# A change to a kernel

A Trainium2 kernel in raw Bass for eight cores. Each change is traced through the code before it is run; then its result is given, and at the end why.

## The inputs

From the reference program:

~~~python
D_MODEL = 1024
BATCH = 8
SEQ = 4096
DEPTH = 1
N_META = 16
SWA_HEADS = 8
SWA_KV_HEADS = 2
SWA_HEAD_DIM = 64
SWA_WIDTH = SWA_HEADS * SWA_HEAD_DIM
SWA_KV_WIDTH = SWA_KV_HEADS * SWA_HEAD_DIM
WINDOW = 128
GLA_HEADS = 4
GLA_WIDTH = D_MODEL - SWA_WIDTH
GLA_V_DIM = GLA_WIDTH // GLA_HEADS
GLA_K_DIM = GLA_V_DIM // 2
GLA_K_WIDTH = GLA_HEADS * GLA_K_DIM
GLA_GATE_RANK = 16
GLA_TAU = 16.0
GLA_CHUNK = 64
D_FF = ((8 * D_MODEL + 3 * 256 - 1) // (3 * 256)) * 256
LN_EPS = 1e-5
RMS_EPS = 1e-6
ALPHA = (2.0 * DEPTH) ** 0.25
BETA = (8.0 * DEPTH) ** -0.25
IN_SPLITS = (SWA_WIDTH, SWA_KV_WIDTH, SWA_KV_WIDTH,
             GLA_K_WIDTH, GLA_K_WIDTH, GLA_WIDTH,
             GLA_WIDTH, GLA_GATE_RANK)
D_IN = int(sum(IN_SPLITS))
NEG_INF = -1e30
def setup_inputs(seed: int = 0) -> dict:
    key = jax.random.key(seed)
    ks = jax.random.split(key, 20)
    f32 = jnp.float32
    nrm = lambda k, shape, s: jax.random.normal(k, shape, dtype=f32) * s
    col_scale = np.ones((D_IN,), dtype=np.float32)
    off = np.concatenate([[0], np.cumsum(IN_SPLITS)])
    col_scale[off[2]:off[3]] = BETA
    col_scale[off[5]:off[6]] = BETA
    return {
        "x": nrm(ks[0], (BATCH, SEQ, D_MODEL), 1.0),
        "meta_tokens": nrm(ks[1], (N_META, D_MODEL), 1.0),
        "ln_in_g": 1.0 + nrm(ks[2], (D_MODEL,), 0.02),
        "ln_in_b": nrm(ks[3], (D_MODEL,), 0.02),
        "w_in": nrm(ks[4], (DEPTH, D_MODEL, D_IN), D_MODEL ** -0.5) * jnp.asarray(col_scale),
        "b_in": nrm(ks[5], (DEPTH, D_IN), 0.02),
        "w_gate_lr2": nrm(ks[6], (DEPTH, GLA_GATE_RANK, GLA_K_WIDTH), GLA_GATE_RANK ** -0.5),
        "b_gate_lr2": nrm(ks[7], (DEPTH, GLA_K_WIDTH), 0.1),
        "attn_sinks": nrm(ks[8], (DEPTH, SWA_HEADS), 0.5),
        "gla_norm_g": 1.0 + nrm(ks[9], (DEPTH, GLA_V_DIM), 0.02),
        "w_out": nrm(ks[10], (DEPTH, D_MODEL, D_MODEL), BETA * D_MODEL ** -0.5),
        "ln1_g": 1.0 + nrm(ks[11], (DEPTH, D_MODEL), 0.02),
        "ln1_b": nrm(ks[12], (DEPTH, D_MODEL), 0.02),
        "w_ffn_gate": nrm(ks[13], (DEPTH, D_MODEL, D_FF), D_MODEL ** -0.5),
        "w_ffn_up": nrm(ks[14], (DEPTH, D_MODEL, D_FF), D_MODEL ** -0.5),
        "w_ffn_down": nrm(ks[15], (DEPTH, D_FF, D_MODEL), BETA * D_FF ** -0.5),
        "ln2_g": 1.0 + nrm(ks[16], (DEPTH, D_MODEL), 0.02),
        "ln2_b": nrm(ks[17], (DEPTH, D_MODEL), 0.02),
    }
~~~

## The kernel

This version passes the check below. Parts that the changes do not touch are left out, as marked.

~~~python
import numpy as np
from contextlib import ExitStack
import ml_dtypes
import concourse.bass as bass
import concourse.mybir as mybir
from concourse.bass_utils import run_bass_kernel_spmd
F32 = mybir.dt.float32
BF16 = mybir.dt.bfloat16
AF = mybir.ActivationFunctionType
ALU = mybir.AluOpType
D = 1024
NM = 16
DFF = 2816
NFC = DFF // 128
ALPHA = 2.0 ** 0.25
LN_EPS = 1e-5
RMS_EPS = 1e-6
TB = 512
LN8 = float(np.log(0.125))
NS = 5
NWI, NWD = 9, 11
C_TRI, C_Q, C_K, C_QG, C_KG, C_GLR, C_GN, C_SINK, C_NH, C_EPS = 0, 128, 136, 138, 140, 142, 143, 144, 152, 156
NC32 = 160
B_ID, B_CUR, B_PREV, B_ONE, B_ONEM = 0, 128, 256, 384, 448
NC16 = 512
V_GLA, V_SWA, V_R = 0, 512, 640
def host_consts():
    bf = ml_dtypes.bfloat16
    j = np.arange(128)[:, None]
    i = np.arange(128)[None, :]
    c = {}
    c16 = np.zeros((128, NC16), np.float32)
# ... lines 33 to 43 left out
    for h in range(8):
        qrows[0, h, :] = slopes[h]
        qrows[1, h, :] = -slopes[h] * np.tile(a, TB // 128)
# ... lines 47 to 50 left out
    kb[0, :, :] = np.tile(a, 5)[None, :]
    kb[2, :, :] = (np.arange(640) // 128)[None, :]
    c["kbrows"] = kb.astype(bf)
    km = np.ones((4, 2, 32, 16), np.float32)
    km[0] = (np.arange(16) - 16.0)[None, None, :]
    km[2] = (1.0 - 4.0 * (np.arange(32) // 4))[None, :, None]
    c["kmrows"] = km.astype(bf)
    return c
def front_steps(b):
    s = [(("k", b, 0), 1.8), (("vs", b, 0), 2.0), (("gl", b, 0), 1.8), (("q", b, 0), 1.8), (("q", b, 1), 1.8)]
    s += [(("lg", b, 0), 1.0), (("lg", b, 1), 1.0), (("sp", b, 0), 0.0), (("q", b, 2), 1.8), (("q", b, 3), 1.8)]
    s += [(("cu", b, 0), 1.0), (("cu", b, 1), 1.0)]
    s += [(("qg", b, 0), 1.8), (("qg", b, 1), 1.8), (("kg", b, 0), 1.8), (("kg", b, 1), 1.8)]
    s += [(("vg", b, 0), 3.6), (("vg", b, 1), 3.6), (("rg", b, 0), 3.6), (("rg", b, 1), 3.6)]
    return s
def tile_steps(b, j):
    half = ("half", 0, 0)
    s = [("sc", b, 2 * j), half, half, ("mk", b, 2 * j), ("kt", b, j), ("am", b, j), half]
    s += [("ot", b, j - 1)] if j > 0 else []
    s += [half, ("pv", b, 2 * j), half]
    s += [("op", b, j - 1), ("n1", b, j - 1)] if j > 0 else []
    s += [("sc", b, 2 * j + 1), half, ("mk", b, 2 * j + 1), ("o", b, j), half]
    s += [("m1", b, j - 1)] if j > 0 else []
    s += [half, ("og", b, j), ("pv", b, 2 * j + 1), half]
    return s
def end_steps(b, nblk, dn):
    nxt = b + 1 < nblk
    d = [[dn[n]] if dn else [] for n in range(22)]
    n0 = lambda kind, j: [(kind, b + 1, j)] if nxt else []
    s = [("c1", b, 0), ("c1", b, 1), ("ot", b, 3)] + d[0] + d[1] + [("op", b, 3), ("n1", b, 3)] + d[2]
    s += d[3] + [("t1", b, 0)] + d[4] + [("m1", b, 3), ("c1", b, 2)] + d[5] + [("t1", b, 1)] + n0("ln", 0) + d[6] + d[7]
    s += [("c1", b, 3), ("t1", b, 2)] + n0("m0", 0) + d[8] + n0("c0", 0) + d[9] + d[10] + [("t1", b, 3)] + n0("t0", 0) + d[11] + n0("ln", 1)
    s += d[12] + n0("m0", 1) + d[13] + n0("c0", 1) + n0("ln", 2) + d[14] + n0("t0", 1)
    s += d[15] + n0("m0", 2) + n0("ln", 3) + d[16] + n0("c0", 2) + d[17] + n0("m0", 3) + d[18] + n0("t0", 2)
    s += d[19] + n0("c0", 3) + d[20] + d[21] + n0("t0", 3)
    return s
def first_order(nblk):
    casts = [("cf", 0, i) for i in range(NFC + NWD)]
    e = lambda *kinds: [(k[:2], 0, int(k[2:])) for k in kinds]
    n0 = lambda kind, j: [(kind, 1, j)] if nblk > 1 else []
    order = [("set", 0, 0)] + e("ln0", "ln1", "m00", "c00", "ln2", "m01", "t00", "c01", "ln3", "m02", "t01", "c02", "ml0", "m03",
                                "t02", "lo0", "c03", "t03")
    steps = [("xl", 1, j) for j in range(4)] if nblk > 1 else []
    steps += [step for step, _ in front_steps(0)][:12]
    steps += e("sc0", "qg0", "mk0", "sc1", "qg1", "mk1", "pv0", "sc2", "kg0", "mk2", "pv1", "sc3", "kg1", "mk3", "pv2", "sc4", "vg0")
    steps += e("mk4", "pv3", "sc5", "vg1", "mk5", "pv4") + n0("ln", 0) + e("sc6", "rg0", "mk6", "pv5") + n0("m0", 0)
    steps += e("sc7", "kt0", "am0", "rg1", "mk7", "pv6") + [("o", 0, 0)]
    steps += e("kt1", "am1", "og0", "pv7", "ot0") + [("o", 0, 1)] + e("kt2", "am2", "og1", "op0", "n10", "ot1") + [("o", 0, 2)]
    steps += e("kt3", "am3", "og2", "m10", "op1", "c10", "n11", "ot2") + [("o", 0, 3)] + e("og3", "m11", "op2", "t10", "c11", "n12")
    steps += e("ot3", "m12", "op3", "t11", "c12", "n13", "t12", "m13", "c13", "t13")
    for n, step in enumerate(steps):
        order.append(step)
        if n >= 20 and n % 4 == 0:
            order += casts[:1]
            casts = casts[1:]
    return order, casts
def spread(order, casts):
    out, n, need = [], 0, {("gu", i): ("cf", 0, i) for i in range(NFC)}
    need.update({("wd", i): ("cf", 0, NFC + i) for i in range(NWD)})
    for step in order:
        kind, b, i = step
        if kind in ("gg", "gp", "dn"):
            c = need[CHUNK[kind](i)]
            while c in casts:
                out.append(casts.pop(0))
        out.append(step)
        n += 1 if n or kind == "gg" else 0
        if casts and n and n % 4 == 0:
            out.append(casts.pop(0))
    return out
def step_order(nblk):
    order, casts = first_order(nblk)
    for b in range(nblk):
        if b == 1:
            order = spread(order, casts)
        halves = [(kind, b, f) for f in range(NFC) for kind in ("gg", "gp")]
        dn = [("dn", b, i) for i in range(22)]
        norms = [(kind, b - 1, j) for j in range(4) for kind in ("n2", "m2")] if b > 0 else []
        if b + 1 == nblk:
            for n, step in enumerate(halves + dn):
                order += [step] + (norms[:1] if n % 3 == 2 else [])
                norms = norms[1:] if n % 3 == 2 else norms
            for j in range(4):
                order += [("dt", b, j)] + [(kind, b, j) for kind in ("n2", "m2")]
            continue
        early = 6
        if b == 0:
            for j in range(4):
                order += [("ln", 1, j)] if j > 0 else []
                order += [halves.pop(0)]
                order += ([("m0", 1, j)] if j > 0 else []) + [("c0", 1, j), halves.pop(0), ("t0", 1, j)]
            early = 0
        else:
            order += [halves.pop(0), halves.pop(0)]
        front = front_steps(b + 1)
        total, at, most = sum(w for _, w in front), 0.0, early
        for n, (step, w) in enumerate(front):
            order.append(step)
            at += w
            order += norms[:1]
            norms = norms[1:]
            while early > max(0.0, most - most * at / total):
                order.append(halves.pop(0))
                early -= 1
        order += [("xl", b + 2, j) for j in range(4)] if b + 2 < nblk else []
        for j in range(4):
            for step in tile_steps(b + 1, j):
                order.append(halves.pop(0) if step[0] == "half" else step)
        order += halves + end_steps(b + 1, nblk, dn)
    return order if nblk > 1 else spread(order, casts)
CHUNK = {"k": lambda i: ("wi", 0), "vs": lambda i: ("wi", 0), "q": lambda i: ("wi", 1 + i // 2), "qg": lambda i: ("wi", 3),
         "kg": lambda i: ("wi", 4), "vg": lambda i: ("wi", 5 + i), "rg": lambda i: ("wi", 7 + i), "gg": lambda i: ("gu", i),
         "gp": lambda i: ("gu", i),
         "dn": lambda i: ("wd", i // 2)}
NBANK = {"lo": 1, "k": 1, "vs": 1, "gl": 1, "lg": 1, "cu": 1, "q": 1, "qg": 1, "kg": 1, "vg": 2, "rg": 2, "kt": 1, "am": 1,
         "o": 2, "ot": 1, "op": 2, "t0": 1, "t1": 1, "sc": 3, "pv": 1}
NBANK_META = {"k": 1, "vs": 1, "gl": 1, "lg": 1, "cu": 1, "kg": 2, "vg": 1, "rg": 1}
def weight_plan(order):
    number, chunks, last = {}, [], []
    for step in order:
        kind, b, i = step
        if kind in CHUNK:
            key = (b,) + CHUNK[kind](i)
            if key[0] == 0 and key[1] == "wi" and key[2] >= 5:
                continue
            if key not in number:
                number[key] = len(chunks)
                chunks.append(key)
                last.append(step)
            last[number[key]] = step
    return number, chunks, last
def bank_plan(order):
    banks, n = {}, 0
    for step in order:
        kind, b, i = step
        k = NBANK.get(kind, 0)
        if kind in NBANK_META and b == 0 and (kind not in ("lg", "cu", "kg") or i == 1) and (kind != "rg" or i == 0):
            k += NBANK_META[kind]
        banks[step] = [(n + m) % 4 for m in range(k)]
        n += k
    return banks
def numbered(order, kinds):
    return {step: n for n, step in enumerate(s for s in order if s[0] in kinds)}
class Waits:
    def __init__(self, engine):
        self.engine, self.met = engine, {}
    def wait_ge(self, s, v):
        if v > self.met.get(s.name, 0):
            self.engine.wait_ge(s, v)
            self.met[s.name] = v
def build(nblk):
    S = nblk * TB
    nc = bass.Bass("TRN2", target_bir_lowering=False, dynamic_dma_scratch_size=4096)
    di = lambda n, s, d=F32: nc.dram_tensor(n, s, d, kind="ExternalInput").ap()
    x = di("x", [S, D])
    meta = di("meta_tokens", [NM, D])
    lnv = di("lnv", [6, D])
    w_in = di("w_in", [NWI, 128, 2048])
    w_glr = di("w_glr", [128, 128])
    c32 = di("c32", [128, NC32])
# ... lines 211 to 219 left out
    out = nc.dram_tensor("out", [S, D], F32, kind="ExternalOutput").ap()
    wi_s = nc.dram_tensor("wi_s", [NWI, 128, 2048], BF16).ap()
    gu_s = nc.dram_tensor("gu_s", [NFC, 128, 2048], BF16).ap()
    wd_s = nc.dram_tensor("wd_s", [NWD, 128, 2048], BF16).ap()
    order = step_order(nblk)
    wnum, wchunks, wlast = weight_plan(order)
    banks = bank_plan(order)
    lnn = numbered(order, ("ml", "ln", "n1", "n2"))
    htn = numbered(order, ("c0", "c1"))
    for step, n in numbered(order, ("t0", "t1")).items():
        assert htn[("c" + step[0][1],) + step[1:]] == n
    wslot = lambda step: wnum[(step[1],) + CHUNK[step[0]](step[2])]
    tok = lambda b, j: 4 * (b % 3) + j
    with ExitStack() as es:
        sb = lambda n, s, d: es.enter_context(nc.sbuf_tensor(n, s, d))
        WS = [sb(f"WS{i}", [128, 2048], BF16) for i in range(NS)]
        W_OUT = sb("W_OUT", [128, 8, D], BF16)
        WGL = sb("WGL", [128, 8, 16], BF16)
        LNC = sb("LNC", [128, 6, D], F32)
        BTOK = sb("BTOK", [128, 1152], F32)
# ... lines 240 to 242 left out
        TOK = [sb(f"TOK{i}", [128, D], F32) for i in range(12)]
        HB = [sb(f"HB{i}", [128, D], BF16) for i in range(2)]
        HT0 = sb("HT0", [128, 8, TB], BF16)
        HMT = sb("HMT", [128, 8, 16], BF16)
        HT1 = sb("HT1", [128, 8, TB], BF16)
        QST = sb("QST", [128, 8, TB], BF16)
        KST = sb("KST", [128, 2, 640], BF16)
        VS = sb("VS", [128, 5, 2, 65], BF16)
        KMT = sb("KMT", [128, 2, 32, 16], BF16)
        VM = sb("VM", [128, 2, 65], BF16)
        PT = [sb(f"PT{i}", [128, 2, TB], BF16) for i in range(2)]
        PTM = sb("PTM", [128, 2, TB], BF16)
        RDEN = sb("RDEN", [128, 2, 4], F32)
        AT = sb("AT", [128, NFC, TB], BF16)
        SGF = [sb(f"SGF{i}", [128, TB], F32) for i in range(2)]
        GLR = sb("GLR", [32, TB], F32)
        GLRM = sb("GLRM", [32, 16], F32)
        GE = sb("GE", [128, 4, 256], F32)
        G32 = sb("G32", [128, 4, TB], F32)
        EBL = sb("EBL", [128, 2, 2, 4], F32)
        QTZ = sb("QTZ", [128, 4, TB], BF16)
        KTT = sb("KTT", [128, 2, TB], BF16)
        VG = sb("VG", [128, 4, TB], BF16)
        KH = sb("KH", [128, 2, 128], BF16)
        AM = sb("AM", [128, 4, 128], BF16)
        U = sb("U", [128, 2, 128], F32)
        SBF = sb("SBF", [128, 2, 128], BF16)
        OGB = sb("OGB", [128, TB], BF16)
        OSB = sb("OSB", [128, 4, TB], BF16)
        OT = [sb(f"OT{i}", [128, 8, 128], BF16) for i in range(2)]
        SQJ = sb("SQJ", [128, TB], BF16)
        SS = sb("SS", [128, 2, 4], F32)
        LNS = [sb(f"LNS{i}", [128, 16], F32) for i in range(4)]
        PB = [es.enter_context(nc.psum_tensor(f"PB{i}", [128, 512], F32)) for i in range(8)]
        PH = [p[:].bitcast(BF16) for p in PB]
        EB1 = G32[:, 0:2, :]
        EB2 = G32[:, 2:4, :]
        TH = [GE[:, 2 * i:2 * i + 2, :] for i in range(2)]
        WX = [AT[:, 4 * i:4 * i + 4, :].rearrange("p a b -> p (a b)") for i in range(4)]
        WOF = TOK[8:12]
        HM = HT1[:].rearrange("p a b -> p (a b)").bitcast(F32)
        XM = HM[0:16, 0:1024]
        GEM = HM[0:16, 1024:1280]
        EB2M = HM[:, 1280:1312].rearrange("p (k t) -> p k t", k=2)
        KTM = HM[:, 1312:1328].bitcast(BF16).rearrange("p (k t) -> p k t", k=2)
        KHM = HM[0:16, 1328:1456].bitcast(BF16)
        VGM = HM[0:16, 1456:1712].bitcast(BF16)
        IDB = C16[:, B_ID:B_ID + 128]
        TRI = C32[:, C_TRI:C_TRI + 128]
        MCUR = C16[:, B_CUR:B_CUR + 128]
        MPREV = C16[:, B_PREV:B_PREV + 128]
        bias = lambda c, rows=slice(0, 128): C32[rows, c:c + 1]
        sem = lambda n: es.enter_context(nc.semaphore(n))
# ... lines 296 to 300 left out
        m_cast = [sem(f"m_cast{i}") for i in range(6)]
        m_wc = [sem(f"m_wc{i}") for i in range(NWI)]
        m_wb = [sem(f"m_wb{i}") for i in range(NWI)]
        m_meta = sem("m_meta")
        (p_meta, p_ht, p_k, p_vs, p_gl, p_lg, p_cu, p_q, p_qg, p_kg, p_vg, p_rg, p_kt, p_a, p_o, p_u, p_ot, p_op,
         p_sc, p_pv, p_gu, p_dn, p_dt) = (sem(n) for n in (
            "p_meta", "p_ht", "p_k", "p_vs", "p_gl", "p_lg", "p_cu", "p_q", "p_qg", "p_kg", "p_vg", "p_rg", "p_kt", "p_a",
            "p_o", "p_u", "p_ot", "p_op", "p_sc", "p_pv", "p_gu", "p_dn", "p_dt"))
        (a_set, a_meta, a_hb, a_ht, a_kp, a_k, a_glr, a_ge, a_sp, a_cu, a_q, a_tg, a_kh, a_sq, a_ot, a_pt, a_ptm, a_sg) = (
            sem(n) for n in ("a_set", "a_meta", "a_hb", "a_ht", "a_kp", "a_k", "a_glr", "a_ge", "a_sp", "a_cu", "a_q", "a_tg", "a_kh",
                             "a_sq", "a_ot", "a_pt", "a_ptm", "a_sg"))
        (d_set, d_meta, d_ls, d_lv, d_lt, d_lo, d_vp, d_vs, d_qg, d_kg, d_vg, d_r, d_rg, d_am, d_u, d_sbf, d_og, d_rd, d_ost,
         d_h1, d_sg, d_at, d_hr, d_pt) = (sem(n) for n in (
# ... lines 314 to 316 left out
        NDSET = 8
# ... lines 318 to 320 left out
        def _(sp):
            on = Waits(sp)
            def load_weights(n):
                b, name, i = wchunks[n]
                if n >= NS:
                    kind, lb, li = wlast[n - NS]
                    if n < 2 * NS:
                        on.wait_ge(m_wb[n - NS], 16)
                    if kind in ("vs", "kg") and lb == 0:
                        on.wait_ge(p_meta, {"vs": 3, "kg": 8}[kind])
                    elif kind == "vs":
                        on.wait_ge(p_vs, lb + 1)
                    elif kind == "q":
# ... lines 334 to 340 left out
                    elif kind == "rg":
                        on.wait_ge(p_rg, 4 * lb + 2 * li + 2)
                    elif kind == "gp":
                        on.wait_ge(p_gu, 2 * (lb * NFC + li) + 2)
                    elif kind == "dn":
                        on.wait_ge(p_dn, lb * 22 + li + 1)
# ... lines 347 to 354 left out
            for step in order:
                kind, b, i = step
                if kind == "set":
                    sp.dma_start(out=XM, in_=meta).then_inc(m_meta, 16)
                    sp.dma_start(out=C32[:], in_=c32).then_inc(m_c32, 16)
                    sp.dma_start(out=C16[:], in_=c16).then_inc(m_c16, 16)
                    sp.dma_start(out=LNC[:, 0, :], in_=lnv[0].partition_broadcast(128)).then_inc(m_ln0, 16)
                    sp.dma_start(out=LNC[:, 1, :], in_=lnv[1].partition_broadcast(128)).then_inc(m_ln0, 16)
                    for j in range(4):
                        sp.dma_start(out=TOK[j][:], in_=x[j * 128:(j + 1) * 128, :]).then_inc(m_x[j], 16)
                    sp.dma_start(out=WG2[:], in_=wg2).then_inc(m_wg2, 16)
                    sp.dma_start(out=BTOK[:], in_=btok.partition_broadcast(128)).then_inc(m_btok, 16)
                    on.wait_ge(g_set, 3)
                    sp.dma_start(out=QST[64:68, :, :], in_=qrows).then_inc(m_aug, 16)
                    sp.dma_start(out=KST[64:68, :, :], in_=kbrows).then_inc(m_aug, 16)
                    sp.dma_start(out=KMT[64:68, :, :, :], in_=kmrows).then_inc(m_aug, 16)
                elif kind == "xl":
                    s = tok(b, i)
                    if b == 1:
                        on.wait_ge(m_wc[NWI - 1], 16)
                    if b >= 3:
                        on.wait_ge(m_out[s], 16 * (b // 3))
                    if b == 2:
                        on.wait_ge(a_set, 7)
                    t = 4 * b + i
                    sp.dma_start(out=TOK[s][:], in_=x[t * 128:(t + 1) * 128, :]).then_inc(m_x[s], 16)
                elif kind in CHUNK and b == 0 and CHUNK[kind](i) == ("wi", kept):
                    c = kept
                    on.wait_ge(m_wc[c], 16)
                    sp.dma_start(out=wi_s[c], in_=WS[c][:] if c < NS else WX[c - NS]).then_inc(m_wb[c], 16)
                    kept += 1
                    if kept == NWI:
                        for k in range(4, 6):
                            sp.dma_start(out=LNC[:, k, :], in_=lnv[k].partition_broadcast(128)).then_inc(m_ln2, 16)
                elif kind in CHUNK and (b,) + CHUNK[kind](i) in wnum and wslot(step) == loaded:
                    load_weights(loaded)
                    loaded += 1
            for s in range(12):
                on.wait_ge(m_out[s], 16 * ((nblk - 1 - s // 4) // 3 + 1))
        @block.gpsimd
        def _(pool):
            on = Waits(pool)
            def cast(c, o, a):
                if c >= 6:
                    on.wait_ge(m_cast[c % 6], 16 * (c // 6))
                pool.dma_start(out=o, in_=a).then_inc(m_cast[c % 6], 16)
            def cast_in(c):
                pool.dma_start(out=WS[c][:] if c < NS else WX[c - NS], in_=w_in[c]).then_inc(m_wc[c], 16)
            for step in order:
                kind, b, i = step
                T = 4 * b + i
                if kind == "set":
                    pool.memset(QST[64:128, :, :], 0.0).then_inc(g_set, 1)
                    pool.memset(KST[64:128, :, :], 0.0).then_inc(g_set, 1)
                    pool.memset(KMT[64:128, :, :, :], 0.0).then_inc(g_set, 1)
                    on.wait_ge(g_set, 3)
                    on.wait_ge(m_x[1], 16)
                    cast_in(0)
                    pool.dma_start(out=WGL[:].rearrange("p k n -> p (k n)"), in_=w_glr).then_inc(m_wgl, 16)
                elif kind == "pv" and b == 0:
                    on.wait_ge(p_pv, i + 1)
                elif kind == "cf":
                    if i < NFC:
                        cast(i, gu_s[i], w_gu[i])
                    else:
                        cast(i, wd_s[i - NFC], w_fd[i - NFC])
                elif kind in ("ml", "ln", "n1", "n2"):
                    n = lnn[step]
                    L = LNS[n % 4][0:16] if kind == "ml" else LNS[n % 4]
                    on.wait_ge(m_c32, 16)
                    on.wait_ge(d_lv, n + 1)
                    pool.tensor_tensor(out=L[:, 14:15], in0=L[:, 14:15], in1=C32[0:L.shape[0], C_NH:C_NH + 1],
                                       op=ALU.pow).then_inc(g_rs, 1)
                    if kind == "ln" and b == 0:
                        cast_in(2 * i + 1)
                        cast_in(2 * i + 2)
                        if i == 3:
# ... lines 432 to 444 left out
        def _(pe):
            on = Waits(pe)
            freed = {}
            def bank(k, s, v):
                if k in freed:
                    on.wait_ge(*freed[k])
                freed[k] = (s, v)
                return PB[k]
            def weights(step):
                kind, b, i = step
                if (b,) + CHUNK[kind](i) not in wnum:
                    c = CHUNK[kind](i)[1]
                    on.wait_ge(m_wc[c], 16)
                    return WX[c - NS]
                n = wslot(step)
                if n < NS:
                    on.wait_ge(m_wc[n], 16)
                    return WS[n]
                on.wait_ge(m_ws[n % NS], 16 * (n // NS))
                return WS[n % NS]
            def mm_group(o, pairs):
                n = len(pairs)
                for idx, (l, r) in enumerate(pairs):
                    ins = pe.matmul(o, lhsT=l, rhs=r, start=(idx == 0), stop=(idx == n - 1))
                return ins
            for step in order:
                kind, b, i = step
                T = 4 * b + i
                tc = slice(i * 128, (i + 1) * 128)
                bk = banks[step]
                if kind in ("k", "vs", "q", "qg", "kg", "vg", "rg", "gl"):
                    on.wait_ge(a_ht, htn[("c0", b, 3)] + 1)
                if kind == "lo":
                    on.wait_ge(m_c16, 16)
                    on.wait_ge(a_meta, 1)
                    bank(bk[0], a_meta, 2)
                    for kk in range(8):
                        ins = pe.transpose(out=PH[bk[0]][:, kk * 16:(kk + 1) * 16], in_=HB[1][0:16, kk * 128:(kk + 1) * 128],
                                           identity=IDB[0:16, 0:16])
                    ins.then_inc(p_meta, 1)
                elif kind in ("t0", "t1"):
                    n = htn[("c" + kind[1], b, i)]
                    on.wait_ge(m_c16, 16)
                    on.wait_ge(a_hb, n + 1)
                    bank(bk[0], a_ht, n + 1)
                    for kk in range(8):
                        ins = pe.transpose(out=PH[bk[0]][:, kk * 128:(kk + 1) * 128], in_=HB[n % 2][:, kk * 128:(kk + 1) * 128],
                                           identity=IDB)
                    ins.then_inc(p_ht, 1)
                elif kind == "k":
                    W = weights(step)
# ... lines 496 to 501 left out
                elif kind == "vs":
                    W = weights(step)
# ... lines 504 to 519 left out
                elif kind == "lg":
# ... lines 521 to 528 left out
                    if b == 0 and i == 1:
                        on.wait_ge(a_meta, 5)
                        o = bank(bk[1], a_meta, 6)
                        pe.matmul(o[0:16, 0:256], lhsT=GLRM[:, :], rhs=WG2[:, :], start=True, stop=True).then_inc(p_meta, 1)
                elif kind == "cu":
                    on.wait_ge(m_c32, 16)
# ... lines 535 to 547 left out
                elif kind == "q":
                    W = weights(step)
# ... lines 550 to 552 left out
                elif kind in ("qg", "kg"):
                    W = weights(step)
# ... lines 555 to 568 left out
                elif kind in ("vg", "rg"):
                    W = weights(step)
                    for m in range(2):
# ... lines 572 to 577 left out
                        ins.then_inc(p_vg if kind == "vg" else p_rg, 1)
                    if b == 0 and kind == "vg":
                        o = bank(bk[2], d_meta, 3 + i)
                        mm_group(o[0:16, 0:256], [(HMT[:, kk, :], W[:, kk * 256:(kk + 1) * 256]) for kk in range(8)]).then_inc(p_meta, 1)
                    elif b == 0 and i == 0:
                        on.wait_ge(a_meta, 10)
                        on.wait_ge(d_meta, 4)
                        o = bank(bk[2], d_meta, 5)
                        for h in range(4):
                            p, r = h // 2, 64 * (h % 2)
                            ins = pe.matmul(o[r:r + 64, p * 128:(p + 1) * 128], lhsT=KHM[:, p * 128 + r:p * 128 + r + 64],
                                            rhs=VGM[:, h * 128:(h + 1) * 128], start=True, stop=True)
                        ins.then_inc(p_meta, 1)
                elif kind == "kt":
                    on.wait_ge(d_kg, 2 * b + 2)
                    bank(bk[0], a_kh, T + 1)
                    for p in range(2):
                        ins = pe.transpose(out=PH[bk[0]][:, p * 128:(p + 1) * 128], in_=KTT[:, p, tc], identity=IDB)
                    ins.then_inc(p_kt, 1)
                elif kind == "am":
                    on.wait_ge(d_qg, 2 * b + 2)
                    o = bank(bk[0], d_am, T + 1)
                    for p in range(2):
                        ins = pe.matmul(o[:, p * 256:(p + 1) * 256], lhsT=KTT[:, p, tc], rhs=QTZ[:, 2 * p:2 * p + 2, tc],
                                        start=True, stop=True)
                    ins.then_inc(p_a, 1)
                elif kind == "o":
# ... lines 605 to 608 left out
                    for h in range(4):
                        pe.matmul(o[:, h * 128:(h + 1) * 128], lhsT=AM[:, h, :], rhs=VG[:, i, h * 128:(h + 1) * 128],
                                  start=True, stop=False)
                        ins = pe.matmul(o[:, h * 128:(h + 1) * 128], lhsT=QTZ[:, h, tc], rhs=SBF[:, h // 2, :],
                                        start=False, stop=True)
                    ins.then_inc(p_o, 1)
                    on.wait_ge(a_kh, T + 1)
                    o = bank(bk[1], d_u, T + 1)
                    for h in range(4):
                        p, r = h // 2, 64 * (h % 2)
                        ins = pe.matmul(o[r:r + 64, p * 128:(p + 1) * 128], lhsT=KH[:, p, r:r + 64],
                                        rhs=VG[:, i, h * 128:(h + 1) * 128], start=True, stop=True)
                    ins.then_inc(p_u, 1)
                elif kind == "ot":
                    on.wait_ge(d_ost, 2 * T + 2)
                    on.wait_ge(d_og, T + 1)
                    bank(bk[0], a_ot, T + 1)
                    for h in range(4):
                        pe.transpose(out=PH[bk[0]][:, h * 128:(h + 1) * 128], in_=OSB[:, i, h * 128:(h + 1) * 128], identity=IDB)
                    for h in range(4):
                        ins = pe.transpose(out=PH[bk[0]][:, 512 + h * 128:640 + h * 128], in_=OGB[:, h * 128:(h + 1) * 128],
                                           identity=IDB)
                    ins.then_inc(p_ot, 1)
                elif kind == "op":
                    on.wait_ge(m_wout, 16)
                    on.wait_ge(a_set, 7)
                    on.wait_ge(a_ot, T + 1)
                    for hf in range(2):
                        o = bank(bk[hf], d_h1, 2 * T + hf + 1)
                        mm_group(o[:, :], [(OT[i % 2][:, kk, :], W_OUT[:, kk, hf * 512:(hf + 1) * 512])
                                           for kk in range(8)]).then_inc(p_op, 1)
                elif kind == "sc":
                    n, j, k = 8 * b + i, i // 2, i % 2
                    t = 4 * b + j
                    qv = QST[:, 4 * k:4 * k + 4, j * 128:(j + 1) * 128]
                    n0 = 2 * n - min(n, 2)
                    on.wait_ge(m_aug, 48)
                    on.wait_ge(a_q, 8 * b + 8)
                    on.wait_ge(a_k, 2 * b + 2)
                    on.wait_ge(a_meta, 4)
                    o = bank(bk[0], a_pt, n0 + 1)
                    pe.matmul(o[:, :], lhsT=KST[:, k, 128 + 128 * j:256 + 128 * j], rhs=qv, start=True,
                              stop=True).then_inc(p_sc, 1)
                    if t > 0:
                        o = bank(bk[1], a_pt, n0 + 2)
                        pe.matmul(o[:, :], lhsT=KST[:, k, 128 * j:128 + 128 * j], rhs=qv, start=True,
                                  stop=True).then_inc(p_sc, 1)
                    o = bank(bk[2], a_ptm, n + 1)
                    pe.matmul(o[0:16, :], lhsT=KMT[:, k, t, :], rhs=qv, start=True, stop=True).then_inc(p_sc, 1)
                elif kind == "pv":
                    n, j, k = 8 * b + i, i // 2, i % 2
                    t = 4 * b + j
                    n0 = 2 * n - min(n, 2)
                    on.wait_ge(d_pt, n + 1)
                    on.wait_ge(a_ptm, n + 1)
                    on.wait_ge(d_vs, b + 1)
                    on.wait_ge(d_meta, 1)
                    on.wait_ge(d_set, NDSET)
                    pb = bank(bk[0], d_ost, n + 1)
                    for g in range(4):
                        o, gc = pb[:, g * 65:(g + 1) * 65], slice(g * 128, (g + 1) * 128)
                        pe.matmul(o, lhsT=PT[k][:, 0, gc], rhs=VS[:, j + 1, k, :], start=True, stop=False)
                        if t > 0:
                            pe.matmul(o, lhsT=PT[k][:, 1, gc], rhs=VS[:, j, k, :], start=False, stop=False)
                        ins = pe.matmul(o, lhsT=PTM[:, k, gc], rhs=VM[:, k, :], start=False, stop=True)
                    ins.then_inc(p_pv, 1)
                elif kind == "gg":
                    n = b * NFC + i
                    W = weights(step)
                    on.wait_ge(a_ht, htn[("c1", b, 3)] + 1)
                    o = bank(4 + 2 * (i % 2), d_sg, n + 1)
                    mm_group(o[:, :], [(W[:, kk * 128:(kk + 1) * 128], HT1[:, kk, :]) for kk in range(8)]).then_inc(p_gu, 1)
                elif kind == "gp":
                    n = b * NFC + i
                    W = weights(step)
                    o = bank(5 + 2 * (i % 2), d_at, n + 1)
                    mm_group(o[:, :], [(W[:, 1024 + kk * 128:1024 + (kk + 1) * 128], HT1[:, kk, :]) for kk in range(8)]).then_inc(p_gu, 1)
                elif kind == "dn":
                    n, hf, s = b * 22 + i, i // 11, i % 11
                    if b + 1 == nblk and i >= 12:
                        continue
                    W = weights(step)
                    own = 0 if b + 1 == nblk and hf == 1 else 4
                    on.wait_ge(d_at, b * NFC + 2 * s + 2)
                    for j in range(4):
                        for sub in range(2):
                            fc = 2 * s + sub
                            w0 = (i % 2) * 1024 + sub * 512
                            if fc == 0:
                                bank(own + j, d_hr, 8 * b + 4 * hf + j + 1)
                            ins = pe.matmul(PB[own + j][:, :], lhsT=AT[:, fc, j * 128:(j + 1) * 128], rhs=W[:, w0:w0 + 512],
                                            start=(fc == 0), stop=(fc == NFC - 1))
                    ins.then_inc(p_dn, 1)
                elif kind == "dt":
                    for m in range(12, 22):
                        W = weights(("dn", b, m))
                        for sub in range(2):
                            fc = 2 * (m - 11) + sub
                            w0 = (m % 2) * 1024 + sub * 512
                            ins = pe.matmul(PB[i][:, :], lhsT=AT[:, fc, tc], rhs=W[:, w0:w0 + 512], start=False, stop=(fc == NFC - 1))
                    ins.then_inc(p_dt, 1)
        @block.scalar
        def _(act):
            on = Waits(act)
            for step in order:
                kind, b, i = step
                T = 4 * b + i
                bk = banks[step]
                if kind == "lo":
                    on.wait_ge(d_lo, lnn[("ml", 0, 0)] + 1)
# ... lines 719 to 725 left out
                    act.activation(out=C32[32:33, C_SINK:C_SINK + 8], in_=C32[32:33, C_SINK:C_SINK + 8], func=AF.Exp).then_inc(a_set, 1)
                elif kind in ("c0", "c1"):
                    n = htn[step]
                    on.wait_ge(d_lo, lnn[("ln" if kind == "c0" else "n1", b, i)] + 1)
                    on.wait_ge(p_ht, n - 1)
                    if n >= 3:
                        on.wait_ge(p_meta, 1)
                    act.activation(out=HB[n % 2][:], in_=TOK[tok(b, i)][:], func=AF.Copy).then_inc(a_hb, 1)
                elif kind in ("t0", "t1"):
                    n = htn[("c" + kind[1], b, i)]
                    dst = HT0 if kind == "t0" else HT1
# ... lines 737 to 739 left out
                elif kind == "k":
                    on.wait_ge(p_k, b + 1)
                    if b > 0:
                        on.wait_ge(a_k, 2 * b)
                        act.activation(out=KST[0:64, :, 0:128], in_=KST[0:64, :, 512:640], func=AF.Copy).then_inc(a_kp, 1)
                        on.wait_ge(a_kp, b)
                    for k in range(2):
# ... lines 747 to 841 left out
                elif kind == "sc":
                    n, k = 8 * b + i, i % 2
                    t = 4 * b + i // 2
                    ns = 3 * n - min(n, 2)
                    on.wait_ge(p_sc, ns + 1)
                    on.wait_ge(p_pv, n - 1)
                    act.activation(out=PT[k][:, 0, :], in_=PB[bk[0]][:, :], func=AF.Exp).then_inc(a_pt, 1)
                    if t > 0:
                        on.wait_ge(p_sc, ns + 2)
                        act.activation(out=PT[k][:, 1, :], in_=PB[bk[1]][:, :], func=AF.Exp).then_inc(a_pt, 1)
                    on.wait_ge(p_sc, ns + (3 if t > 0 else 2))
                    on.wait_ge(d_set, NDSET)
                    act.activation(out=PTM[0:16, k, :], in_=PB[bk[2]][0:16, :], func=AF.Exp).then_inc(a_ptm, 1)
                elif kind == "gg":
                    n = b * NFC + i
                    on.wait_ge(p_gu, 2 * n + 1)
                    on.wait_ge(d_at, n - 1)
                    act.activation(out=SGF[i % 2][:], in_=PB[4 if i % 2 == 0 else 6][:, :], func=AF.Tanh, scale=0.5).then_inc(a_sg, 1)
        @block.vector
        def _(dve):
            on = Waits(dve)
            def norm_first(n, t, L, gain):
                P = t.shape[0]
                on.wait_ge(d_lo, n - 3)
                dve.bn_stats(out=L[:, 0:6], in_=t[:, 0:512])
                dve.bn_stats(out=L[:, 6:12], in_=t[:, 512:1024]).then_inc(d_ls, 1)
                on.wait_ge(d_ls, 2 * n + 1)
                dve.bn_aggr(out=L[:, 12:14], in_=L[:, 0:12]).then_inc(d_ls, 1)
                on.wait_ge(d_ls, 2 * n + 2)
                dve.tensor_scalar(out=L[:, 14:15], in0=L[:, 13:14], scalar1=LN_EPS, scalar2=None, op0=ALU.add).then_inc(d_lv, 1)
                dve.scalar_tensor_tensor(out=t, in0=t, scalar=L[:, 12:13], in1=LNC[0:P, gain, :], op0=ALU.subtract,
                                         op1=ALU.mult).then_inc(d_lt, 1)
            def norm_last(n, t, L, gain):
                P = t.shape[0]
                on.wait_ge(g_rs, n + 1)
                on.wait_ge(d_lt, n + 1)
                dve.scalar_tensor_tensor(out=t, in0=t, scalar=L[:, 14:15], in1=LNC[0:P, gain + 1, :], op0=ALU.mult,
                                         op1=ALU.add).then_inc(d_lo, 1)
            for step in order:
                kind, b, i = step
                T = 4 * b + i
# ... lines 883 to 1030 left out
                elif kind == "mk":
                    n = 8 * b + i
                    nt = 1 if n < 2 else 2
                    on.wait_ge(m_c16, 16)
                    on.wait_ge(a_pt, 2 * n - min(n, 2) + nt)
                    v = PT[n % 2][:, 0:nt, :].rearrange("p t (g q) -> p t g q", g=4)
                    dve.tensor_tensor(out=v, in0=v, in1=C16[:, B_CUR:B_CUR + 128 * nt].rearrange("p (t q) -> p t q", t=nt).unsqueeze(2)
# ... lines 1038 to 1061 left out
                elif kind == "gp":
                    n = b * NFC + i
                    on.wait_ge(p_gu, 2 * n + 2)
                    on.wait_ge(d_sg, n + 1)
                    for c in range(NS, NWI):
# ... lines 1067 to 1074 left out
                elif kind == "dn" and i % 11 == 10 and not (b + 1 == nblk and i == 21):
# ... lines 1076 to 1078 left out
                    for j in range(4):
                        t = TOK[tok(b, j)]
                        on.wait_ge(d_lo, lnn[("n1", b, j)] + 1)
                        dve.scalar_tensor_tensor(out=t[:, cs], in0=t[:, cs], scalar=ALPHA, in1=PB[4 + j][:, :],
                                                 op0=ALU.mult, op1=ALU.add).then_inc(d_hr, 1)
# ... lines 1084 to 1120 left out
def kernel(**inputs):
    Bn, S, _ = np.asarray(inputs["x"]).shape
    nc = build(S // TB)
    in_maps = [lay_out(inputs, bi) for bi in range(Bn)]
    res = run_bass_kernel_spmd(nc, in_maps, core_ids=list(range(Bn)))
    return np.stack([np.asarray(r["out"], dtype=np.float32) for r in res.results], axis=0)
~~~

## The check

Each version is built for the chip and then run in the instruction-level simulator with its race detector on. The run must end, and the outputs must be finite and agree with the reference within bounds. A version can fail by a data race, a semaphore race, a deadlock, NaN or inf, wrong values, a read of memory that it has not written, or a refusal by the build. The simulator fills memory that was never written with NaN and refuses most reads of bytes that still belong to an earlier tile.

## Change 1, to the kernel above

~~~diff
--- before.py
+++ after.py
@@ -77,7 +77,7 @@
     nxt = b + 1 < nblk
     d = [[dn[n]] if dn else [] for n in range(22)]
     n0 = lambda kind, j: [(kind, b + 1, j)] if nxt else []
-    s = [("c1", b, 0), ("c1", b, 1), ("ot", b, 3)] + d[0] + d[1] + [("op", b, 3), ("n1", b, 3)] + d[2]
+    s = [("c1", b, 0), ("c1", b, 1)] + d[0] + [("ot", b, 3)] + d[1] + [("op", b, 3), ("n1", b, 3)] + d[2]
     s += d[3] + [("t1", b, 0)] + d[4] + [("m1", b, 3), ("c1", b, 2)] + d[5] + [("t1", b, 1)] + n0("ln", 0) + d[6] + d[7]
     s += [("c1", b, 3), ("t1", b, 2)] + n0("m0", 0) + d[8] + n0("c0", 0) + d[9] + d[10] + [("t1", b, 3)] + n0("t0", 0) + d[11] + n0("ln", 1)
     s += d[12] + n0("m0", 1) + d[13] + n0("c0", 1) + n0("ln", 2) + d[14] + n0("t0", 1)
@@ -90,14 +90,16 @@
     n0 = lambda kind, j: [(kind, 1, j)] if nblk > 1 else []
     order = [("set", 0, 0)] + e("ln0", "ln1", "m00", "c00", "ln2", "m01", "t00", "c01", "ln3", "m02", "t01", "c02", "ml0", "m03",
                                 "t02", "lo0", "c03", "t03")
-    steps = [("xl", 1, j) for j in range(4)] if nblk > 1 else []
-    steps += [step for step, _ in front_steps(0)][:12]
-    steps += e("sc0", "qg0", "mk0", "sc1", "qg1", "mk1", "pv0", "sc2", "kg0", "mk2", "pv1", "sc3", "kg1", "mk3", "pv2", "sc4", "vg0")
-    steps += e("mk4", "pv3", "sc5", "vg1", "mk5", "pv4") + n0("ln", 0) + e("sc6", "rg0", "mk6", "pv5") + n0("m0", 0)
-    steps += e("sc7", "kt0", "am0", "rg1", "mk7", "pv6") + [("o", 0, 0)]
-    steps += e("kt1", "am1", "og0", "pv7", "ot0") + [("o", 0, 1)] + e("kt2", "am2", "og1", "op0", "n10", "ot1") + [("o", 0, 2)]
-    steps += e("kt3", "am3", "og2", "m10", "op1", "c10", "n11", "ot2") + [("o", 0, 3)] + e("og3", "m11", "op2", "t10", "c11", "n12")
-    steps += e("ot3", "m12", "op3", "t11", "c12", "n13", "t12", "m13", "c13", "t13")
+    steps = [("xl", 1, j) for j in range(4)]
+    steps += [step for step, _ in front_steps(0)][:5] + n0("ln", 0) + [step for step, _ in front_steps(0)][5:10] + n0("ln", 1) + n0("m0", 0)
+    steps += [step for step, _ in front_steps(0)][10:12]
+    steps += e("sc0", "qg0", "mk0") + n0("m0", 1) + e("sc1", "qg1", "mk1", "pv0") + n0("ln", 2) + e("sc2", "kg0", "mk2", "pv1") + n0("m0", 2)
+    steps += e("sc3", "kg1", "mk3", "pv2") + n0("ln", 3) + e("sc4", "vg0", "mk4", "pv3") + n0("m0", 3)
+    steps += n0("c0", 0) + e("sc5", "vg1", "mk5", "pv4") + n0("c0", 1) + e("sc6", "rg0", "mk6", "pv5", "sc7", "kt0", "am0", "rg1", "mk7", "pv6")
+    steps += [("o", 0, 0)] + n0("t0", 0) + e("kt1", "am1", "og0", "pv7") + n0("t0", 1) + n0("c0", 2) + n0("c0", 3) + e("ot0") + [("o", 0, 1)] + n0("t0", 2)
+    steps += e("kt2", "am2", "og1", "op0", "n10") + n0("t0", 3) + e("ot1") + [("o", 0, 2)] + [("k", 1, 0)]
+    steps += e("kt3", "am3", "og2", "m10", "op1", "c10", "n11", "ot2") + [("o", 0, 3)] + [("vs", 1, 0), ("q", 1, 0)] + e("og3", "m11", "op2", "t10", "c11", "n12")
+    steps += e("ot3", "m12") + [("q", 1, 1), ("q", 1, 2)] + e("op3", "t11", "c12", "n13", "t12") + [("q", 1, 3)] + e("m13", "c13", "t13")
     for n, step in enumerate(steps):
         order.append(step)
         if n >= 20 and n % 4 == 0:
@@ -135,14 +137,14 @@
             continue
         early = 6
         if b == 0:
-            for j in range(4):
-                order += [("ln", 1, j)] if j > 0 else []
-                order += [halves.pop(0)]
-                order += ([("m0", 1, j)] if j > 0 else []) + [("c0", 1, j), halves.pop(0), ("t0", 1, j)]
+            for j in range(8):
+                order.append(halves.pop(0))
             early = 0
         else:
             order += [halves.pop(0), halves.pop(0)]
         front = front_steps(b + 1)
+        if b == 0:
+            front = [f for f in front if f[0][0] not in ("k", "vs", "q")]
         total, at, most = sum(w for _, w in front), 0.0, early
         for n, (step, w) in enumerate(front):
             order.append(step)
@@ -184,6 +186,12 @@
     for step in order:
         kind, b, i = step
         k = NBANK.get(kind, 0)
+        if b == 0 and kind in ("sc", "pv", "op"):
+            banks[step] = {"sc": [4, 5, 6], "pv": [7], "op": [4 + 2 * (i % 2), 5 + 2 * (i % 2)]}[kind]
+            continue
+        if b == 1 and kind in ("t0", "k", "vs", "q"):
+            banks[step] = [6 + i % 2]
+            continue
         if kind in NBANK_META and b == 0 and (kind not in ("lg", "cu", "kg") or i == 1) and (kind != "rg" or i == 0):
             k += NBANK_META[kind]
         banks[step] = [(n + m) % 4 for m in range(k)]
@@ -371,7 +379,7 @@
                 elif kind == "xl":
                     s = tok(b, i)
                     if b == 1:
-                        on.wait_ge(m_wc[NWI - 1], 16)
+                        on.wait_ge(m_wc[4], 16)
                     if b >= 3:
                         on.wait_ge(m_out[s], 16 * (b // 3))
                     if b == 2:
@@ -413,6 +421,8 @@
                     pool.dma_start(out=WGL[:].rearrange("p k n -> p (k n)"), in_=w_glr).then_inc(m_wgl, 16)
                 elif kind == "pv" and b == 0:
                     on.wait_ge(p_pv, i + 1)
+                elif kind == "gp" and b == 0:
+                    on.wait_ge(p_gu, 2 * i + 2)
                 elif kind == "cf":
                     if i < NFC:
                         cast(i, gu_s[i], w_gu[i])
@@ -646,15 +656,13 @@
                     on.wait_ge(a_q, 8 * b + 8)
                     on.wait_ge(a_k, 2 * b + 2)
                     on.wait_ge(a_meta, 4)
-                    o = bank(bk[0], a_pt, n0 + 1)
-                    pe.matmul(o[:, :], lhsT=KST[:, k, 128 + 128 * j:256 + 128 * j], rhs=qv, start=True,
-                              stop=True).then_inc(p_sc, 1)
+                    own = bank(bk[0], a_pt, n0 + 1)
+                    prev = bank(bk[1], a_pt, n0 + 2) if t > 0 else None
+                    met = bank(bk[2], a_ptm, n + 1)
+                    pe.matmul(own[:, :], lhsT=KST[:, k, 128 + 128 * j:256 + 128 * j], rhs=qv, start=True, stop=True).then_inc(p_sc, 1)
                     if t > 0:
-                        o = bank(bk[1], a_pt, n0 + 2)
-                        pe.matmul(o[:, :], lhsT=KST[:, k, 128 * j:128 + 128 * j], rhs=qv, start=True,
-                                  stop=True).then_inc(p_sc, 1)
-                    o = bank(bk[2], a_ptm, n + 1)
-                    pe.matmul(o[0:16, :], lhsT=KMT[:, k, t, :], rhs=qv, start=True, stop=True).then_inc(p_sc, 1)
+                        pe.matmul(prev[:, :], lhsT=KST[:, k, 128 * j:128 + 128 * j], rhs=qv, start=True, stop=True).then_inc(p_sc, 1)
+                    pe.matmul(met[0:16, :], lhsT=KMT[:, k, t, :], rhs=qv, start=True, stop=True).then_inc(p_sc, 1)
                 elif kind == "pv":
                     n, j, k = 8 * b + i, i // 2, i % 2
                     t = 4 * b + j
~~~

### Trace

1. The hunks in the diff's order:
- `end_steps`: `("ot", b, 3)` moves behind `d[0]`.
- `first_order`: block 1's `ln`, `m0`, `c0`, `t0` and `k`, `vs`, `q` are threaded into block 0. This touches TOK4..7, LNS, HB, HT0, KST, VS, QST. `xl` and the block 1 projections lose the `nblk > 1` guard.
- `step_order`: eight plain halves of block 0 come first, and `front` is filtered.
- `bank_plan`: block 0 `sc` takes 4,5,6, `pv` 7, `op` 4,5 or 6,7; block 1 `t0`, `k`, `vs`, `q` take 6 or 7.
- SP `xl` waits on `m_wc[4]` instead of `m_wc[8]`.
- Pool waits for `p_gu` at block 0 `gp`.
- PE `sc` reserves its three banks before the first matmul.

2. `ot` move. `dn` claims no rotating bank, so `n` in `bank_plan` is unchanged. `op(b,3)` still follows `ot(b,3)` and keeps `on.wait_ge(a_ot, T + 1)`. This closes.

3. Does the build's `assert` on transposes hold? The `c` order is c0(1,0), c0(1,1), c0(1,2), c0(1,3), c1(0,0)..., numbers 4, 5, 6, 7, 8. The `t` order is t0(1,0), t0(1,1), t0(1,2), t0(1,3), t1(0,0)..., also 4..8. It holds. With SEQ 4096, `nblk` is 8, so the unguarded block 1 steps exist.

4. HB has two buffers. The new run is c4, c5, t4, t5, c6, c7, t6, t7, c8. ACT waits `on.wait_ge(p_ht, n - 1)`: c6 needs `p_ht` 5, meaning transpose 4 is done with HB[0]. c7 needs 6 and c8 needs 7. Every such `t` stands earlier in the order, so there is neither a race nor a cycle.

5. Layer norm slots: numbers 0..4 are block 0 plus meta, 5..8 are ln(1,0..3), and 9 onward are n1(0,j). LNS[n % 4] is guarded by `on.wait_ge(d_lo, n - 3)`. ln(1,0), n=5, needs `d_lo` 2; ln(1,3), n=8, needs 5, which is meta's last. n1(0,0), n=9, needs 6, which is m0(1,0), long past. The `m0` calls run in number order, so `d_lo` and `g_rs` keep counting correctly. Pool reaches each `pow` after waits on earlier steps only (`pv(0,0)` comes before ln(1,2), for example). The sequence cannot lock.

6. `xl` now waits `m_wc[4]`. `cast_in(4)` is issued at ln(0,1), before `xl` in the order. The destinations are TOK4..7; the named staging alias `WOF = TOK[8:12]` and `HM` (in HT1) do not overlap them. DVE's own wait on `m_x` lies in unprinted lines. The old wait protected no printed bytes. This closes for the printed code.

7. HT0: can t0(1,0) overwrite it under a block 0 projection? The last block 0 readers, rg(0,0) and rg(0,1), precede `("o",0,0)`, hence precede t0(1,0). The ACT wait before t0's copy is in lines 737 to 739, left out. The four increments of `p_rg` occur earlier, so no lock could arise from a wait on them.

8. Banks, through the PE's `freed` table, which is keyed by bank and covers 4..7 as well as 0..3. sc0 frees 4 with `a_pt` 1, 6 with `a_ptm` 1; sc1 has n0 = 1, so bank 4 is freed at `a_pt` 2; sc2 has n0 = 2, so 4 and 5 at 3 and 4. This matches ACT's increments: one, one, then two per step. pv frees 7 with `d_ost` n+1.
The chain on 6 is sc7 (`a_ptm` 8), t0(1,0) (`a_ht` 5), t0(1,2) (7), k(1,0), op1, vs(1,0), q(1,0), q(1,2), op3, then gg(0,1). The chain on 7 is pv7 (`d_ost` 8), t0(1,1), t0(1,3), op1, q(1,1), op3, q(1,3), then gp(0,1).

9. Is a releasing reader ever placed after the next claimant? n1(0,1), a possible reader of op1, precedes vs(1,0); n1(0,3) precedes q(1,3) after op3. pv7 precedes t0(1,1). op2 and gg(0,0) on 4 have n1(0,0) and n1(0,2) ahead of them. No claim points forward. ACT `sc` reads `PB[bk[0]]`, `bk[1]`, `bk[2]`, the same table as PE. Some other readers are unprinted; the printed convention is `bk = banks[step]`.

10. `sc` hunk. The three banks of one step are distinct (4,5,6 or three successive of the rotation), so a step never waits on its own release. At t = 0 `prev` is None and unused. `p_sc` keeps two or three increments in the order ACT expects. The added waits refer only to earlier steps.

11. KST, QST and VS: does early k(1,0) overwrite operands of block 0 scores? It stands after sc7. On ACT, sc7's `on.wait_ge(p_sc, ns + 3)` came earlier in program order, so every score matmul has completed before ACT writes KST or QST. `vs(1,0)` stands after pv7, so VS readers lie behind; its exact DVE wait is unprinted.

12. Weights: numbering becomes 0..4 for block 0, 5, 6, 7 for (1,wi,0..2), 8.. for gu. Chunk 5 goes to slot 0, last used by vs(0,0): waits `m_wb[0]` and `p_meta` 3. Here `m_wb[0]` also covers the source wi_s[0]; likewise chunks 6 and 7 have matching `m_wb[1]`, `m_wb[2]`. Chunk 9 in slot 4 waits `p_meta` 8. Chunk 10 in slot 0 waits `p_vs` 2, after vs(1,0); chunk 11 follows q(1,1). SP has stored all nine chunks by rg(0,1), before k(1,0). PE waits `m_ws` 16 for 5..9, consistent.

13. Pool's new wait: PE raises `p_gu` to 2i+2 at gp(0,i). The gu cast for that chunk is placed before gg(0,i) by `first_order`, so it is issued before Pool stops. Later casts are needed only by later steps. One engine raises the semaphore monotonically, so no semaphore race follows.

14. Counts: eight halves removed up front equal the eight of the former loop, so `tile_steps` still finds its halves. The filtered front drops exactly the k, vs and q already placed: k, vs, q0..q3, six steps, no duplicate or loss. The block 1 `gl` waits `a_ht` 8, long met.

15. Nothing printed breaks. The riskiest new access is block 1's `t0`, `k`, `vs`, `q` sharing PSUM banks 6 and 7 with `sc`, `pv` and `op`; it is closed by `on.wait_ge(*freed[k])`. The Trainium skill's PSUM page makes a same-bank overlap of two engines an error, so this line matters. The remaining doubt is the unprinted waits at `t0`, `vs` and `q`. The forecast is a pass.

Verdict before the run: it passes the check (chance of passing: 80 in 100).

### Result

The version passed the check. It also gave the right result on a Trainium2 chip.

## Why change 1 passed

A near version deadlocked:

~~~text
DeadlockException: Deadlock detected!
simulate(): machine quiescent with 5 timeline(s) still parked — deadlock:
  Core 0: PE waits for DVE, DVE waits for PE.
  Core 0: PE is stuck at I-1911 (EventSemaphore, just before kernel.py:608): d_og (Sem222) is 0 and must be >= 1. DVE I-14301 (TensorScalarPtr, kernel.py:1033) would add 1, but comes 7 instructions after I-14294, where DVE is stuck; 31 more instructions would add to it.
  Core 0: DVE is stuck at I-14294 (EventSemaphore, just before kernel.py:1009): p_a (Sem178) is 1 and must be >= 2. PE I-1913 (Matmult, kernel.py:608) would add 1, but comes 2 instructions after I-1911, where PE is stuck; 30 more instructions would add to it.
[cut]
~~~

From that version to this one:

~~~diff
--- before.py
+++ after.py
@@ -189,4 +189,7 @@
         if b == 0 and kind in ("sc", "pv", "op"):
             banks[step] = {"sc": [4, 5, 6], "pv": [7], "op": [4 + 2 * (i % 2), 5 + 2 * (i % 2)]}[kind]
+            continue
+        if b == 1 and kind in ("t0", "k", "vs", "q"):
+            banks[step] = [6 + i % 2]
             continue
         if kind in NBANK_META and b == 0 and (kind not in ("lg", "cu", "kg") or i == 1) and (kind != "rg" or i == 0):
~~~

The place most easily broken is the rotation of banks 0 to 3 around block 0's tile 1. The new order there is `o(0,0)`, `t0(1,0)`, `kt(0,1)`, `am(0,1)`, `og(0,0)`. `o` claims two banks; `kt` and `am` claim one each, four in all, so `am(0,1)` gets the last bank still free of `o(0,0)`.

This holds only because `if b == 1 and kind in ("t0", "k", "vs", "q")` sets `[6 + i % 2]` and continues before `n += k`, so `t0(1,0)` takes no turn in the rotation.

The near version lacks that branch. With `o(0,0)` on n and n+1, `t0(1,0)` takes n+2, `kt(0,1)` n+3, and `am(0,1)` wraps to n, the first bank of `o(0,0)`. The message shows the result: PE is stuck at I-1911 for `d_og` >= 1, before the `p_a` matmul I-1913; DVE is stuck at I-14294 for `p_a` >= 2, seven instructions before I-14301, which would raise `d_og`. The line in `o` that ties its first bank to `d_og` is left out; the message supplies it.

In the passing order `ot(0,0)` is the next claimant of n, and it stands after `og(0,0)`. The rule, from `bank` and the message: a bank's release must not stand behind its next claimant in the other engine's program order when that engine waits there for the claimant's result.

The trace in hindsight. The reasons are only partly the real ones. Step 9 asked the right question, "Is a releasing reader ever placed after the next claimant?", but worked it only for banks 4 to 7; the rotation 0 to 3, where the near version locked, was never counted.

Step 15 named banks 6 and 7 as the riskiest and `on.wait_ge(*freed[k])` as the closing line. That wait prevents overlap, but in the near version a wait of this kind is where PE stuck. What closes the case is that block 1's early steps leave the rotation.

Step 7 (the `t0` waits), step 9 (some readers) and step 11 (the `vs` wait) rested on left-out lines. The pass settles those doubts for this program and this checker.

To carry over. When steps are threaded into an order that hands out PSUM banks by rotation, recount the claims between each claimant and its releasing step, and check that the next claimant of the same bank does not stand before that release.
